# A change to a kernel

A Trainium2 kernel in Tile. Each change is traced through the code before it is run; then its result is given, and at the end why.

## The inputs

From the reference program:

~~~python
D_MODEL = 2048
BATCH = 1
SEQ = 256
DEPTH = 1
HEAD_DIM = 128
ATTN_GROUPS = ((128, 1), (512, 4), (2048, 16))
HEADS_PER_GROUP = 4
N_ATTN_HEADS = HEADS_PER_GROUP * len(ATTN_GROUPS)
ATTN_WIDTH = N_ATTN_HEADS * HEAD_DIM
ATTN_OUT_WIDTH = HEADS_PER_GROUP * HEAD_DIM
ROPE_THETA = 10000.0
POOL_WINDOWS = (2, 4, 8, 16)
POOL_GROUP_DIM = D_MODEL // 8
POOL_WIDTH = len(POOL_WINDOWS) * POOL_GROUP_DIM
N_MEM = 256
MEM_HEADS = 4
MEM_HEAD_DIM = D_MODEL // 8
MEM_WIDTH = MEM_HEADS * MEM_HEAD_DIM
N_BRANCHES = 3
IN_COLS = POOL_WIDTH + 3 * ATTN_WIDTH + MEM_WIDTH + N_BRANCHES * D_MODEL
D_FF = 5632
EPS = 1e-6
NEG = -1e30
kernel_name = "hybrid_gated_pool_dilated_mem_encoder"
_drawn_inputs = setup_inputs
def setup_inputs(seed: int = 0) -> dict:
    key = jax.random.key(seed)
    ks = iter(jax.random.split(key, 32))
    L = DEPTH
    def w(shape, fan_in):
        return jax.random.normal(next(ks), shape, jnp.float32) * fan_in ** -0.5
    def gain(shape):
        return 1.0 + 0.02 * jax.random.normal(next(ks), shape, jnp.float32)
    return {
        "x": jax.random.normal(next(ks), (BATCH, SEQ, D_MODEL), jnp.float32),
        "mem": jax.random.normal(next(ks), (BATCH, N_MEM, D_MODEL), jnp.float32),
        "positions": jnp.broadcast_to(jnp.arange(SEQ, dtype=jnp.int32), (BATCH, SEQ)),
        "ffn1_norm": gain((L, D_MODEL)),
        "ffn1_w_gate": w((L, D_MODEL, D_FF), D_MODEL),
        "ffn1_w_up": w((L, D_MODEL, D_FF), D_MODEL),
        "ffn1_w_down": w((L, D_FF, D_MODEL), D_FF),
        "mix_norm": gain((L, D_MODEL)),
        "w_in": w((L, D_MODEL, IN_COLS), D_MODEL),
        "b_gate": 0.01 * jax.random.normal(next(ks), (L, N_BRANCHES * D_MODEL), jnp.float32),
        "pool_w": w((L, len(POOL_WINDOWS), POOL_GROUP_DIM, POOL_GROUP_DIM), POOL_GROUP_DIM),
        "pool_scale": gain((L, POOL_WIDTH)),
        "mem_norm": gain((L, D_MODEL)),
        "w_mem_kv": w((L, D_MODEL, 2 * MEM_WIDTH), D_MODEL),
        "w_up_pool": w((L, POOL_WIDTH, D_MODEL), POOL_WIDTH),
        "w_up_attn": w((L, ATTN_OUT_WIDTH, D_MODEL), ATTN_OUT_WIDTH),
        "w_up_mem": w((L, MEM_WIDTH, D_MODEL), MEM_WIDTH),
        "w_out": w((L, D_MODEL, D_MODEL), D_MODEL),
        "ffn2_norm": gain((L, D_MODEL)),
        "ffn2_w_gate": w((L, D_MODEL, D_FF), D_MODEL),
        "ffn2_w_up": w((L, D_MODEL, D_FF), D_MODEL),
        "ffn2_w_down": w((L, D_FF, D_MODEL), D_FF),
        "final_norm": gain((D_MODEL,)),
    }
def setup_inputs(seed=0):
    import zlib
    import numpy as np
    out = dict(_drawn_inputs(seed))
    spreads = {}
    factors = {'ffn1_norm': 6.409,
     'mix_norm': 5.801,
     'b_gate': 35.837,
     'pool_scale': 20.088,
     'mem_norm': 35.058,
     'ffn2_norm': 25.261,
     'final_norm': 21.102}
    for name, (base, spread) in spreads.items():
        noise = np.random.default_rng([zlib.crc32(name.encode()), seed]).standard_normal(out[name].shape)
        drawn = base * np.exp(spread * noise) if base else spread * noise
        out[name] = __import__('jax').numpy.asarray(drawn.astype(out[name].dtype))
    for name, factor in factors.items():
        out[name] = (out[name] * factor).astype(out[name].dtype)
    return out
~~~

## The kernel

This version passes the check below.

~~~python
from contextlib import ExitStack
import numpy as np
import concourse.bass as bass
import concourse.tile as tile
from concourse import mybir
from concourse._compat import with_exitstack
F32 = mybir.dt.float32
F32R = mybir.dt.float32r
BF16 = mybir.dt.bfloat16
I32 = mybir.dt.int32
AF = mybir.ActivationFunctionType
ALU = mybir.AluOpType
AX = mybir.AxisListType
P = 128
S = 256
T = S // P
D = 2048
KB = D // P
DFF = 5632
CW = 512
NCH = D // CW
EPS = 1e-6
NEG = -1e30
HEADS = 4
GROUPS = ((128, 1), (512, 4), (2048, 16))
WINDOWS = (2, 4, 8, 16)
POOLW = 1024
ATTNW = 1536
MEMW = 1024
C_Q = POOLW
C_K = C_Q + ATTNW
C_V = C_K + ATTNW
C_M = C_V + ATTNW
C_G = C_M + MEMW
ROUND = 1.5 * 2.0 ** 23
ROUND_FAR = 1.5 * 2.0 ** 33
def turn_parts():
    from fractions import Fraction
    pi = Fraction(
        314159265358979323846264338327950288419716939937510582097494459230781640628620899,
        10 ** 80,
    )
    rest = 1 / (2 * pi)
    parts = []
    for bits in (14, 26, 38, 50, 62):
        n = int(rest * 2 ** bits)
        parts.append(float(n) / 2.0 ** bits)
        rest -= Fraction(n, 2 ** bits)
    return parts
@with_exitstack
def tile_encoder_layer(ctx: ExitStack, tc: tile.TileContext, a: dict, out: bass.AP):
    nc = tc.nc
    sb = ctx.enter_context(tc.tile_pool(name="sb", bufs=1))
    ps = ctx.enter_context(tc.tile_pool(name="ps", bufs=1, space=bass.MemoryType.PSUM))
    count = [0]
    def nm(s):
        count[0] += 1
        return f"{s}{count[0]}"
    def slot(shape, dtype=F32, name="slot"):
        return sb.tile(shape, dtype, tag="slot", bufs=14, name=nm(name))
    def lslot():
        return slot([P, 2, 4, S], F32R, "lhs")
    def tmp(shape, name="tmp"):
        return sb.tile(shape, F32, tag="tmp", bufs=4, name=nm(name))
    def small(shape, name="sm"):
        return sb.tile(shape, F32, tag="small", bufs=12, name=nm(name))
    def acc_tile():
        return ps.tile([P, T, CW], F32, tag="acc", bufs=2, name=nm("acc"))
    def bank(shape):
        return ps.tile(shape, F32, tag="bank", bufs=4, name=nm("bank"))
    def split(hi, lo, src, scale=None):
        if scale is None:
            nc.scalar.activation(hi, src, AF.Copy)
            nc.vector.tensor_sub(lo, src, hi.bitcast(F32))
        else:
            nc.scalar.activation(hi, src, AF.Copy, scale=scale)
            nc.vector.scalar_tensor_tensor(lo, src, scale, hi.bitcast(F32), op0=ALU.mult, op1=ALU.subtract)
    def weights(w, row, col, piece=4):
        wf = sb.tile([P, 4, CW], F32, tag="wf", bufs=3, name=nm("wf"))
        block = w[col // CW, row // CW].rearrange("p (k c) -> p k c", k=4)
        for k in range(0, 4, piece):
            nc.sync.dma_start(out=wf[:, k : k + piece], in_=block[:, k : k + piece])
        halves = []
        for j in range(0, 4, 2):
            wh = sb.tile([P, 2, CW], F32R, tag="wh", bufs=3, name=nm("wh"))
            wl = sb.tile([P, 2, CW], F32R, tag="wl", bufs=3, name=nm("wl"))
            for k in range(0, 2, min(piece, 2)):
                r = slice(k, k + min(piece, 2))
                split(wh[:, r], wl[:, r], wf[:, j + r.start : j + r.stop])
            halves.append((wh, wl))
        return halves
    later = []
    def flush():
        work = later[:]
        later.clear()
        for f in work:
            f()
    def gemm(lhs, w, row, col, before=None, piece=None, last=False):
        acc = acc_tile()
        n = 4 * len(lhs)
        order = []
        for kb in range(0, n, 4):
            order += [[(kb + k, t) for t in range(T)] for k in range(4)]
        if last:
            tail = sum(order[-4:], [])
            order = order[:-4] + [[x for x in tail if x[1] == t] for t in range(T)]
        W = {}
        for pairs in order:
            for kb, t in pairs:
                if kb // 4 not in W:
                    if before is not None:
                        before(kb // 4)
                    W[kb // 4] = weights(w, row + kb * P, col, piece(kb // 4) if piece else 4)
                if t == 0 and kb == min(4, n // 2):
                    flush()
                wh, wl = W[kb // 4][kb // 2 % 2]
                L = lhs[kb // 4]
                hi = L[:, 0, kb % 4, t * P : (t + 1) * P]
                lo = L[:, 1, kb % 4, t * P : (t + 1) * P]
                nc.tensor.matmul(acc[:, t], lo, wh[:, kb % 2], start=kb == 0, stop=False)
                nc.tensor.matmul(acc[:, t], hi, wh[:, kb % 2], start=False, stop=False)
                nc.tensor.matmul(acc[:, t], hi, wl[:, kb % 2], start=False, stop=kb == n - 1)
        return acc
    gains = sb.tile([P, 4 * KB + 8], F32, name="gains")
    nc.sync.dma_start(out=gains, in_=a["gains"])
    ident = sb.tile([P, P], F32, name="ident")
    g_ffn1, g_mix, g_mem, g_ffn2 = (gains[:, i * KB : (i + 1) * KB] for i in range(4))
    pool_scale = gains[:, 4 * KB :]
    X = sb.tile([P, T, D], F32, name="X")
    def chunk_lhs(L, src, n, gain, pieces=(4,), queue=None):
        xt = tmp([P, 4, S], "xt")
        k = 0
        for m in pieces:
            (queue or nc.scalar).dma_start(out=xt[:, k : k + m], in_=src[:, 4 * n + k : 4 * n + k + m, :])
            k += m
        for k in range(4):
            split(L[:, 0, k], L[:, 1, k], xt[:, k], gain[:, 4 * n + k : 4 * n + k + 1])
    def transpose_into(L, src, gain=None):
        for half in range(2):
            b = bank([P, 2, S])
            for k in range(2):
                for t in range(T):
                    c = (2 * half + k) * P
                    nc.tensor.transpose(b[:, k, t * P : (t + 1) * P], src[:, t, c : c + P], ident)
            if gain is None:
                split(L[:, 0, 2 * half : 2 * half + 2], L[:, 1, 2 * half : 2 * half + 2], b)
            else:
                for k in range(2):
                    j = 2 * half + k
                    split(L[:, 0, j], L[:, 1, j], b[:, k], gain[:, j : j + 1])
    def transposed(src, gain=None):
        L = lslot()
        later.append(lambda: transpose_into(L, src, gain))
        return L
    def sumsq(ssq, t, n, src):
        junk = sb.tile([P, CW], BF16, tag="junk", bufs=1, name=nm("junk"))
        nc.scalar.activation(junk, src, AF.Square, accum_out=ssq[:, t, n : n + 1])
    def rstd_of(ssq, nt=T):
        r = sb.tile([P, nt], F32, tag="rstd", bufs=3, name=nm("rstd"))
        v, q = small([P, nt]), small([P, nt])
        nc.vector.reduce_sum(v, ssq, axis=AX.X)
        nc.vector.tensor_scalar(v, v, 1.0 / D, EPS, op0=ALU.mult, op1=ALU.add)
        nc.scalar.activation(q, v, AF.Sqrt)
        nc.vector.reciprocal(r, q)
        nc.vector.tensor_mul(q, r, r)
        nc.vector.tensor_mul(q, q, v)
        nc.vector.tensor_scalar(q, q, -0.5, 1.5, op0=ALU.mult, op1=ALU.add)
        nc.vector.tensor_mul(r, r, q)
        return r
    def ssq_tile():
        return sb.tile([P, T, NCH], F32, tag="ssq", bufs=2, name=nm("ssq"))
    lhs1 = [lslot() for _ in range(NCH)]
    ssq1 = ssq_tile()
    rstd1 = []
    def load_x(n):
        chunk_lhs(lhs1[n], a["xT"], n, g_ffn1, (1, 1, 2) if n == 0 else (4,), nc.sync)
        if n == 1:
            for t in range(T):
                nc.scalar.dma_start(out=X[:, t], in_=a["x"][t * P : (t + 1) * P, :])
            nc.scalar.dma_start(out=ident, in_=a["ident"])
    def norm_x():
        for t in range(T):
            for n in range(NCH):
                sumsq(ssq1, t, n, X[:, t, n * CW : (n + 1) * CW])
        rstd1.append(rstd_of(ssq1))
    def ffn(lhs, rstd, w_gate, w_up, w_down, after_chunk, first=None, side=()):
        side = list(side)
        done = 0
        for part, chunks in enumerate(((0, 6), (6, 11))):
            hT = []
            for c in range(*chunks):
                first_kw = {}
                if c == 0 and first is not None:
                    first_kw = dict(before=first, piece=lambda k: 1 if k == 0 else 4)
                acc = gemm(lhs, w_gate, 0, c * CW, **first_kw)
                if c == 0 and first is not None:
                    norm_x()
                r = rstd[0]
                s = tmp([P, T, CW], "silu")
                for t in range(T):
                    nc.scalar.activation(s[:, t], acc[:, t], AF.Silu, scale=r[:, t : t + 1])
                if side:
                    later.append(side.pop(0))
                acc = gemm(lhs, w_up, 0, c * CW)
                for t in range(T):
                    nc.vector.scalar_tensor_tensor(
                        s[:, t], acc[:, t], r[:, t : t + 1], s[:, t], op0=ALU.mult, op1=ALU.mult
                    )
                hT.append(transposed(s))
                if side:
                    later.append(side.pop(0))
            for n in range(NCH):
                last = part == 1 and n == NCH - 1 and first is None
                acc = gemm(hT, w_down, done * CW, n * CW, last=last)
                for t in range(T):
                    xs = X[:, t, n * CW : (n + 1) * CW]
                    nc.vector.scalar_tensor_tensor(xs, acc[:, t], 0.5, xs, op0=ALU.mult, op1=ALU.add)
                    if part == 1:
                        after_chunk(n, t)
                if side:
                    later.append(side.pop(0))
            done = chunks[1]
        assert not side
    mask = sb.tile([P, T, 2 * S], F32, name="mask")
    rope = sb.tile([P, T, 2, P], F32, name="rope")
    H = 64
    def rope_pieces():
        freq = tmp([P, H], "freq")
        pos_i = sb.tile([P, T], I32, name="pos_i")
        pos = small([P, T], "pos")
        work = slot([P, 14, T * H], F32, "angle")
        hi_r = slot([P, T * H], F32R, "hi_r")
        whole = slot([P, 10, T * H], F32, "whole")
        ang, hi, lo, acc = work[:, 10], work[:, 11], work[:, 12], work[:, 13]
        prod = work[:, :10]
        def load():
            nc.scalar.dma_start(out=mask, in_=a["mask"])
            nc.scalar.dma_start(out=freq, in_=a["freq"])
            nc.scalar.dma_start(out=pos_i, in_=a["positions"])
        def angles():
            nc.vector.tensor_copy(pos, pos_i)
            for t in range(T):
                nc.vector.tensor_scalar(ang[:, t * H : (t + 1) * H], freq, pos[:, t : t + 1], None, op0=ALU.mult)
            nc.vector.tensor_copy(hi_r, ang)
            nc.vector.tensor_copy(hi, hi_r.bitcast(F32))
            nc.vector.tensor_sub(lo, ang, hi)
            for i, part in enumerate(turn_parts()):
                nc.vector.tensor_scalar(work[:, i], lo, part, None, op0=ALU.mult)
                nc.vector.tensor_scalar(work[:, 5 + i], hi, part, None, op0=ALU.mult)
        def within(m):
            nc.vector.tensor_scalar(whole, prod, m, -m, op0=ALU.add, op1=ALU.add)
            nc.vector.tensor_sub(prod, prod, whole)
        def wrap(x):
            nc.vector.tensor_scalar(whole[:, 0], x, ROUND, -ROUND, op0=ALU.add, op1=ALU.add)
            nc.vector.tensor_sub(x, x, whole[:, 0])
        def total():
            nc.vector.tensor_add(acc, work[:, 4], work[:, 9])
            wrap(acc)
            for i in (3, 8, 2, 7, 1, 6, 0, 5):
                nc.vector.tensor_add(acc, acc, work[:, i])
                wrap(acc)
        def tables():
            quarter = ang
            nc.vector.tensor_scalar_add(quarter, acc, 0.25)
            wrap(quarter)
            scale = float(np.float32(2 * np.pi))
            for t in range(T):
                c, s = quarter[:, t * H : (t + 1) * H], acc[:, t * H : (t + 1) * H]
                nc.scalar.activation(rope[:, t, 0, :H], c, AF.Sin, scale=scale)
                nc.scalar.activation(rope[:, t, 0, H:], c, AF.Sin, scale=scale)
                nc.scalar.activation(rope[:, t, 1, :H], s, AF.Sin, scale=-scale)
                nc.scalar.activation(rope[:, t, 1, H:], s, AF.Sin, scale=scale)
        return [load, angles, lambda: within(ROUND_FAR), lambda: within(ROUND), total, tables]
    mem_lhs_in = []
    mem_rstd = []
    def mem_pieces():
        ssq = ssq_tile()
        def squares(t):
            mt = slot([P, D], F32, "mem")
            nc.scalar.dma_start(out=mt, in_=a["mem"][t * P : (t + 1) * P, :])
            for n in range(NCH):
                sumsq(ssq, t, n, mt[:, n * CW : (n + 1) * CW])
            if t == T - 1:
                mem_rstd.append(rstd_of(ssq))
        def operand(n):
            L = lslot()
            chunk_lhs(L, a["memT"], n, g_mem)
            mem_lhs_in.append(L)
        return [lambda t=t: squares(t) for t in range(T)], [lambda n=n: operand(n) for n in range(NCH)]
    def idle():
        pass
    def side_work():
        mem_ssq, mem_ops = mem_pieces()
        pieces = rope_pieces()
        pieces = [idle] + pieces + [idle] + mem_ssq
        pieces += [idle] * (12 + NCH - len(pieces)) + [idle, idle]
        for f in mem_ops:
            pieces += [f, idle]
        return pieces
    lhs_mix = []
    ssq2 = ssq_tile()
    def after1(n, t):
        src = X[:, :, n * CW : (n + 1) * CW]
        sumsq(ssq2, t, n, src[:, t])
        if t == T - 1:
            lhs_mix.append(transposed(src, g_mix[:, 4 * n : 4 * n + 4]))
    ffn(
        lhs1, rstd1, a["ffn1_w_gate"], a["ffn1_w_up"], a["ffn1_w_down"], after1,
        first=load_x, side=side_work(),
    )
    rstd2 = rstd_of(ssq2)
    def to_columns(dst, src, nblk):
        for j0 in range(0, nblk, 2):
            b = bank([P, 2, S])
            for k in range(2):
                for t in range(T):
                    c = (j0 + k) * P
                    nc.tensor.transpose(b[:, k, t * P : (t + 1) * P], src[:, t, c : c + P], ident)
            nc.scalar.activation(dst[:, j0 : j0 + 2], b, AF.Copy)
    def scaled_copy(dst, acc, r):
        for t in range(T):
            nc.scalar.activation(dst[:, t], acc[:, t], AF.Copy, scale=r[:, t : t + 1])
    kmT = slot([P, 8, S], F32, "kmT")
    v_m = slot([P, T, MEMW], F32, "v_m")
    for n in range(4):
        acc = gemm(mem_lhs_in, a["w_mem_kv"], 0, n * CW)
        if n < 2:
            s = tmp([P, T, CW], "km")
            scaled_copy(s, acc, mem_rstd[0])
            later.append(lambda n=n, s=s: to_columns(kmT[:, 4 * n : 4 * n + 4], s, 4))
        else:
            scaled_copy(v_m[:, :, (n - 2) * CW : (n - 1) * CW], acc, mem_rstd[0])
    w_in = a["w_in"]
    band = slot([P, 4, T, S], F32R, "band")
    band_f = slot([P, 4, T, S], F32, "band_f")
    nc.scalar.dma_start(out=band_f, in_=a["band"])
    for g in range(4):
        nc.scalar.activation(band[:, g], band_f[:, g], AF.Copy)
    pool_lhs = [lslot(), lslot()]
    def pooling(n, u):
        inv = tmp([P, 2, S], "inv")
        nc.scalar.dma_start(out=inv, in_=a["inv_count"][:, 2 * n : 2 * n + 2, :])
        pw_f = tmp([P, 4, S], "pool_w")
        nc.scalar.dma_start(
            out=pw_f, in_=a["pool_w"][2 * n : 2 * n + 2].rearrange("g (k p) d -> p (g k) d", p=P)
        )
        pw = lslot()
        split(pw[:, 0], pw[:, 1], pw_f)
        pooled = lslot()
        for g in range(2):
            b = bank([P, 2, S])
            for cb in range(2):
                c = (2 * g + cb) * P
                for kb in range(T):
                    for part in (1, 0):
                        nc.tensor.matmul(
                            b[:, cb], u[:, part, kb, c : c + P], band[:, 2 * n + g, kb],
                            start=kb == 0 and part == 1, stop=kb == T - 1 and part == 0,
                        )
            m = tmp([P, 2, S], "mean")
            nc.vector.tensor_mul(m, b, inv[:, g].unsqueeze(1).to_broadcast([P, 2, S]))
            r = slice(2 * g, 2 * g + 2)
            split(pooled[:, 0, r], pooled[:, 1, r], m)
        L = pool_lhs[n]
        for g in range(2):
            b = bank([P, 2, S])
            for db in range(2):
                for cb in range(2):
                    j = 2 * g + cb
                    c = slice(db * P, (db + 1) * P)
                    for x, y in ((1, 0), (0, 0), (0, 1)):
                        nc.tensor.matmul(
                            b[:, db], pw[:, x, j, c], pooled[:, y, j],
                            start=cb == 0 and x == 1, stop=cb == 1 and y == 1,
                        )
            for db in range(2):
                j = 2 * g + db
                s = pool_scale[:, 4 * n + j : 4 * n + j + 1]
                split(L[:, 0, j], L[:, 1, j], b[:, db], s)
    for n in range(2):
        acc = gemm(lhs_mix, w_in, 0, n * CW)
        u = slot([P, 2, T, CW], F32R, "u")
        for t in range(T):
            split(u[:, 0, t], u[:, 1, t], acc[:, t], rstd2[:, t : t + 1])
        later.append(lambda n=n, u=u: pooling(n, u))
    qmT = slot([P, 8, S], F32, "qmT")
    for n in range(2):
        acc = gemm(lhs_mix, w_in, 0, C_M + n * CW)
        s = tmp([P, T, CW], "qm")
        scaled_copy(s, acc, rstd2)
        later.append(lambda n=n, s=s: to_columns(qmT[:, 4 * n : 4 * n + 4], s, 4))
    mem_lhs = [lslot(), lslot()]
    def mem_head(h):
        b = bank([P, T, S])
        for t in range(T):
            for db in range(2):
                j = 2 * h + db
                nc.tensor.matmul(b[:, t], qmT[:, j, t * P : (t + 1) * P], kmT[:, j], start=db == 0, stop=db == 1)
        mx, den = small([P, T]), small([P, T])
        scale = 256 ** -0.5
        nc.vector.reduce_max(mx, b, axis=AX.X)
        nc.vector.tensor_scalar(mx, mx, -scale, None, op0=ALU.mult)
        p = tmp([P, T, S], "pm")
        for t in range(T):
            nc.scalar.activation(
                p[:, t], b[:, t], AF.Exp, bias=mx[:, t : t + 1], scale=scale, accum_out=den[:, t : t + 1]
            )
        nc.vector.reciprocal(den, den)
        for t in range(T):
            nc.vector.tensor_scalar(p[:, t], p[:, t], den[:, t : t + 1], None, op0=ALU.mult)
        return p
    def mem_values(h, p):
        pT = tmp([P, 2, S], "pmT")
        to_columns(pT, p, 2)
        b = bank([P, 2, S])
        for db in range(2):
            for mb in range(2):
                c = h * 256 + db * P
                nc.tensor.matmul(b[:, db], v_m[:, mb, c : c + P], pT[:, mb], start=mb == 0, stop=mb == 1)
        L = mem_lhs[h // 2]
        j = 2 * (h % 2)
        split(L[:, 0, j : j + 2], L[:, 1, j : j + 2], b)
    merged = [slot([P, T, 2 * CW], F32, "merged") for _ in range(2)]
    def merged_chunk(n):
        return merged[n // 2][:, :, (n % 2) * CW : (n % 2 + 1) * CW]
    def gated(i, n, lhs, w_up, first, beside=None):
        bg = sb.tile([P, CW], F32, tag="bg", bufs=2, name=nm("bg"))
        nc.scalar.dma_start(
            out=bg, in_=a["b_gate"][:, i * D + n * CW : i * D + (n + 1) * CW].partition_broadcast(P)
        )
        acc = gemm(lhs_mix, w_in, 0, C_G + i * D + n * CW)
        g = tmp([P, T, CW], "gate")
        for t in range(T):
            nc.vector.scalar_tensor_tensor(
                g[:, t], acc[:, t], rstd2[:, t : t + 1], bg, op0=ALU.mult, op1=ALU.add
            )
        nc.scalar.activation(g, g, AF.Sigmoid)
        if beside is not None:
            later.append(beside)
        acc = gemm(lhs, w_up, 0, n * CW)
        m = merged_chunk(n)
        for t in range(T):
            if first:
                nc.vector.tensor_mul(m[:, t], acc[:, t], g[:, t])
            else:
                nc.vector.tensor_mul(g[:, t], acc[:, t], g[:, t])
                nc.vector.tensor_add(m[:, t], m[:, t], g[:, t])
    for n in range(NCH):
        probs = []
        later.append(lambda h=n, probs=probs: probs.append(mem_head(h)))
        gated(0, n, pool_lhs, a["w_up_pool"], True, lambda h=n, probs=probs: mem_values(h, probs[0]))
    for t in range(T):
        nc.vector.tensor_scalar(rope[:, t], rope[:, t], rstd2[:, t : t + 1], None, op0=ALU.mult)
    qkT = [slot([P, 2, HEADS, S], F32, "qkT") for _ in GROUPS]
    v01 = slot([P, 2, T, CW], F32, "v01")
    values = [v01[:, 0], v01[:, 1], slot([P, T, CW], F32, "v2")]
    for g in range(3):
        for sel, c0 in enumerate((C_Q, C_K)):
            acc = gemm(lhs_mix, w_in, 0, c0 + g * CW)
            r = tmp([P, T, CW], "rot")
            s = tmp([P, T, CW], "swap")
            for t in range(T):
                src = acc[:, t].rearrange("p (h d) -> p h d", h=HEADS)
                rt = r[:, t].rearrange("p (h d) -> p h d", h=HEADS)
                st = s[:, t].rearrange("p (h d) -> p h d", h=HEADS)
                cos, sin = rope[:, t, 0], rope[:, t, 1]
                nc.vector.tensor_mul(rt, src, cos.unsqueeze(1).to_broadcast([P, HEADS, P]))
                nc.vector.tensor_mul(
                    st[:, :, :H], src[:, :, H:], sin[:, :H].unsqueeze(1).to_broadcast([P, HEADS, H])
                )
                nc.vector.tensor_mul(
                    st[:, :, H:], src[:, :, :H], sin[:, H:].unsqueeze(1).to_broadcast([P, HEADS, H])
                )
                nc.vector.tensor_add(r[:, t], r[:, t], s[:, t])
            later.append(lambda g=g, sel=sel, r=r: to_columns(qkT[g][:, sel], r, 4))
        acc = gemm(lhs_mix, w_in, 0, C_V + g * CW)
        scaled_copy(values[g], acc, rstd2)
    attn_lhs = [lslot()]
    def scores(h):
        p = tmp([P, T, 2 * S], "p")
        for t in range(T):
            b = bank([P, 2 * S])
            blk = slice(t * P, (t + 1) * P)
            nc.tensor.matmul(b[:, :S], qkT[0][:, 0, h, blk], qkT[0][:, 1, h], start=True, stop=True)
            for g in (1, 2):
                c = S + (g - 1) * P
                nc.tensor.matmul(
                    b[:, c : c + P], qkT[g][:, 0, h, blk], qkT[g][:, 1, h, blk], start=True, stop=True
                )
            nc.vector.tensor_add(p[:, t], b, mask[:, t])
        mx, den = small([P, T]), small([P, T])
        scale = 128 ** -0.5
        nc.vector.reduce_max(mx, p, axis=AX.X)
        nc.vector.tensor_scalar(mx, mx, -scale, None, op0=ALU.mult)
        for t in range(T):
            nc.scalar.activation(
                p[:, t], p[:, t], AF.Exp, bias=mx[:, t : t + 1], scale=scale, accum_out=den[:, t : t + 1]
            )
        nc.vector.reciprocal(den, den)
        for t in range(T):
            nc.vector.tensor_scalar(p[:, t], p[:, t], den[:, t : t + 1], None, op0=ALU.mult)
        return p
    def mix_values(h, p):
        pT = tmp([P, 4, S], "pT")
        to_columns(pT, p, 4)
        b = bank([P, S])
        cols = slice(h * P, (h + 1) * P)
        for mb in range(T):
            nc.tensor.matmul(b, values[0][:, mb, cols], pT[:, mb], start=mb == 0, stop=False)
        for g in (1, 2):
            for t in range(T):
                blk = slice(t * P, (t + 1) * P)
                nc.tensor.matmul(
                    b[:, blk], values[g][:, t, cols], pT[:, 1 + g, blk], start=False, stop=g == 2 and t == T - 1
                )
        split(attn_lhs[0][:, 0, h], attn_lhs[0][:, 1, h], b)
    for n in range(NCH):
        probs = []
        later.append(lambda h=n, probs=probs: probs.append(scores(h)))
        gated(2, n, mem_lhs, a["w_up_mem"], False, lambda h=n, probs=probs: mix_values(h, probs[0]))
    merged_lhs = []
    for n in range(NCH):
        gated(1, n, attn_lhs, a["w_up_attn"], False)
        merged_lhs.append(transposed(merged_chunk(n)))
    lhs3 = []
    ssq3 = ssq_tile()
    for n in range(NCH):
        acc = gemm(merged_lhs, a["w_out"], 0, n * CW)
        xs = X[:, :, n * CW : (n + 1) * CW]
        for t in range(T):
            nc.vector.tensor_add(xs[:, t], acc[:, t], xs[:, t])
            sumsq(ssq3, t, n, xs[:, t])
        lhs3.append(transposed(xs, g_ffn2[:, 4 * n : 4 * n + 4]))
    rstd3 = rstd_of(ssq3)
    ssq4 = ssq_tile()
    gf = slot([P, D], F32, "gf")
    XG = [slot([P, D], F32, "xg") for _ in range(T)]
    def after2(n, t):
        c = slice(n * CW, (n + 1) * CW)
        if n == 0 and t == 0:
            nc.scalar.dma_start(out=gf, in_=a["final_norm"].partition_broadcast(P))
        sumsq(ssq4, t, n, X[:, t, c])
        nc.vector.tensor_mul(XG[t][:, c], X[:, t, c], gf[:, c])
        if n == NCH - 1:
            r = rstd_of(ssq4[:, t : t + 1], 1)
            cut = D // 2
            nc.vector.tensor_scalar(XG[t][:, :cut], XG[t][:, :cut], r, None, op0=ALU.mult)
            nc.sync.dma_start(out=out[t * P : (t + 1) * P, :cut], in_=XG[t][:, :cut])
            nc.scalar.activation(XG[t][:, cut:], XG[t][:, cut:], AF.Copy, scale=r)
            nc.scalar.dma_start(out=out[t * P : (t + 1) * P, cut:], in_=XG[t][:, cut:])
    ffn(lhs3, [rstd3], a["ffn2_w_gate"], a["ffn2_w_up"], a["ffn2_w_down"], after2)
_MATRICES = [
    "ffn1_w_gate", "ffn1_w_up", "ffn1_w_down", "w_in", "w_mem_kv",
    "w_up_pool", "w_up_attn", "w_up_mem", "w_out", "ffn2_w_gate", "ffn2_w_up", "ffn2_w_down",
]
def _token_order():
    r = np.arange(16).reshape(4, 4).T.reshape(-1)
    return (r[:, None] + 16 * np.arange(S // 16)).reshape(-1)
def _constants():
    i = _token_order()
    blocks = i.reshape(T, P)
    near = np.abs(blocks[:, :, None] - i) <= GROUPS[0][0] // 2
    apart = blocks[:, :, None] - blocks[:, None, :]
    keep = np.concatenate([near] + [apart % dil == 0 for _, dil in GROUPS[1:]], axis=2)
    mask = np.where(keep, 0.0, NEG).astype(np.float32).transpose(1, 0, 2)
    bands, counts = [], []
    for w in WINDOWS:
        lo, hi = np.clip(i - w // 2, 0, S), np.clip(i + w // 2 + 1, 0, S)
        inside = (i[:, None] >= lo) & (i[:, None] < hi)
        bands.append(inside - (hi - lo) * np.eye(S))
        counts.append(hi - lo)
    band = np.stack(bands).astype(np.float32).reshape(4, T, P, S).transpose(2, 0, 1, 3)
    inv = np.float32(1) / np.stack(counts).astype(np.float32)
    freq = np.float32(10000.0) ** (-np.arange(64, dtype=np.float32) / np.float32(64))
    return {
        "ident": np.eye(P, dtype=np.float32),
        "mask": mask,
        "band": band,
        "inv_count": np.broadcast_to(inv, (P, 4, S)),
        "freq": np.broadcast_to(freq.astype(np.float32), (P, 64)),
    }
def kernel(**inputs):
    import concourse.bacc as _bacc
    from concourse.bass_utils import run_bass_kernel_spmd as _run
    i = {k: np.asarray(v) for k, v in inputs.items()}
    order = _token_order()
    x = i["x"][0][order]
    def columns(v):
        return v.reshape(-1, P).T
    def blocks(v):
        return v.reshape(S, KB, P).transpose(2, 1, 0)
    def tiles(w):
        k, n = w.shape
        w = w.reshape(k // CW, 4, P, n // CW, CW).transpose(3, 0, 2, 1, 4)
        return w.reshape(n // CW, k // CW, P, 4 * CW)
    arrays = {
        "x": x,
        "xT": blocks(x),
        "mem": i["mem"][0],
        "memT": blocks(i["mem"][0]),
        "positions": i["positions"][0][order].reshape(T, P).T,
        "gains": np.concatenate(
            [columns(i[k][0]) for k in ("ffn1_norm", "mix_norm", "mem_norm", "ffn2_norm", "pool_scale")], axis=1
        ),
        "final_norm": i["final_norm"].reshape(1, D),
    }
    for k in _MATRICES:
        arrays[k] = tiles(i[k][0])
    arrays["b_gate"] = i["b_gate"]
    arrays["pool_w"] = i["pool_w"][0]
    arrays.update(_constants())
    arrays = {f"in_{k}": np.ascontiguousarray(v) for k, v in arrays.items()}
    nc = _bacc.Bacc("TRN2", target_bir_lowering=False, num_devices=1)
    args = {
        k[3:]: nc.dram_tensor(k, v.shape, mybir.dt.from_np(v.dtype), kind="ExternalInput").ap()
        for k, v in arrays.items()
    }
    out = nc.dram_tensor("out", (S, D), F32, kind="ExternalOutput").ap()
    with tile.TileContext(nc) as tc:
        tile_encoder_layer(tc, args, out)
    r = _run(nc, [arrays], core_ids=[0])
    y = np.empty((1, S, D), np.float32)
    y[0, order] = r.results[0]["out"]
    return y
~~~

## The check

Each version is built for the chip and then run in the instruction-level simulator with its race detector on. The run must end, and the outputs must be finite and agree with the reference within bounds. A version can fail by a data race, a semaphore race, a deadlock, NaN or inf, wrong values, a read of memory that it has not written, or a refusal by the build. The simulator fills memory that was never written with NaN and refuses most reads of bytes that still belong to an earlier tile. Tile gives a tile its slot at its first write; tiles of one tag take their slots in the order in which the code first writes them, while other ready work may be reordered; a deadlock over slots is found when the kernel is built.

## Change 1, to the kernel above

~~~diff
--- before.py
+++ after.py
@@ -60,8 +60,10 @@
         return sb.tile(shape, dtype, tag="slot", bufs=14, name=nm(name))
     def lslot():
         return slot([P, 2, 4, S], F32R, "lhs")
-    def tmp(shape, name="tmp"):
-        return sb.tile(shape, F32, tag="tmp", bufs=4, name=nm(name))
+    def tmp(shape, name="tmp", dtype=F32):
+        return sb.tile(shape, dtype, tag="tmp", bufs=4, name=nm(name))
+    def half_tmp(shape, dtype, name):
+        return sb.tile(shape, dtype, tag="half", bufs=2, name=nm(name))
     def small(shape, name="sm"):
         return sb.tile(shape, F32, tag="small", bufs=12, name=nm(name))
     def acc_tile():
@@ -90,13 +92,19 @@
             halves.append((wh, wl))
         return halves
     later = []
+    pending = set()
+    def pop(n):
+        for _ in range(min(n, len(later))):
+            later.pop(0)()
     def flush():
-        work = later[:]
-        later.clear()
-        for f in work:
-            f()
+        while later:
+            later.pop(0)()
     def gemm(lhs, w, row, col, before=None, piece=None, last=False):
-        acc = acc_tile()
+        if last:
+            parts = [bank([P, CW]) for _ in range(T)]
+        else:
+            acc = acc_tile()
+            parts = [acc[:, t] for t in range(T)]
         n = 4 * len(lhs)
         order = []
         for kb in range(0, n, 4):
@@ -111,19 +119,20 @@
                     if before is not None:
                         before(kb // 4)
                     W[kb // 4] = weights(w, row + kb * P, col, piece(kb // 4) if piece else 4)
-                if t == 0 and kb == min(4, n // 2):
+                L = lhs[kb // 4]
+                if t == 0 and kb % 4 == 0 and id(L) in pending:
                     flush()
+                if t == 0 and kb % 2 == 0 and kb:
+                    pop(2)
                 wh, wl = W[kb // 4][kb // 2 % 2]
-                L = lhs[kb // 4]
                 hi = L[:, 0, kb % 4, t * P : (t + 1) * P]
                 lo = L[:, 1, kb % 4, t * P : (t + 1) * P]
-                nc.tensor.matmul(acc[:, t], lo, wh[:, kb % 2], start=kb == 0, stop=False)
-                nc.tensor.matmul(acc[:, t], hi, wh[:, kb % 2], start=False, stop=False)
-                nc.tensor.matmul(acc[:, t], hi, wl[:, kb % 2], start=False, stop=kb == n - 1)
-        return acc
+                nc.tensor.matmul(parts[t], lo, wh[:, kb % 2], start=kb == 0, stop=False)
+                nc.tensor.matmul(parts[t], hi, wh[:, kb % 2], start=False, stop=False)
+                nc.tensor.matmul(parts[t], hi, wl[:, kb % 2], start=False, stop=kb == n - 1)
+        return parts
     gains = sb.tile([P, 4 * KB + 8], F32, name="gains")
     nc.sync.dma_start(out=gains, in_=a["gains"])
-    ident = sb.tile([P, P], F32, name="ident")
     g_ffn1, g_mix, g_mem, g_ffn2 = (gains[:, i * KB : (i + 1) * KB] for i in range(4))
     pool_scale = gains[:, 4 * KB :]
     X = sb.tile([P, T, D], F32, name="X")
@@ -135,22 +144,28 @@
             k += m
         for k in range(4):
             split(L[:, 0, k], L[:, 1, k], xt[:, k], gain[:, 4 * n + k : 4 * n + k + 1])
-    def transpose_into(L, src, gain=None):
-        for half in range(2):
-            b = bank([P, 2, S])
-            for k in range(2):
-                for t in range(T):
-                    c = (2 * half + k) * P
-                    nc.tensor.transpose(b[:, k, t * P : (t + 1) * P], src[:, t, c : c + P], ident)
-            if gain is None:
-                split(L[:, 0, 2 * half : 2 * half + 2], L[:, 1, 2 * half : 2 * half + 2], b)
-            else:
-                for k in range(2):
-                    j = 2 * half + k
-                    split(L[:, 0, j], L[:, 1, j], b[:, k], gain[:, j : j + 1])
+    def turn_pieces(dst, src):
+        to = dst.rearrange("p k (t i c) -> p t k i c", t=T, c=32)
+        frm = src.rearrange("p t (k j c) -> p t k j c", j=4, c=32)
+        def piece(i):
+            for j in range(4):
+                nc.vector.transpose(to[32 * j : 32 * j + 32, :, :, i], frm[32 * i : 32 * i + 32, :, :, j])
+        return [lambda i=i: piece(i) for i in range(4)]
     def transposed(src, gain=None):
         L = lslot()
-        later.append(lambda: transpose_into(L, src, gain))
+        pending.add(id(L))
+        y = tmp([P, 4, S], "turned")
+        def split_piece(half):
+            r = slice(2 * half, 2 * half + 2)
+            if gain is None:
+                split(L[:, 0, r], L[:, 1, r], y[:, r])
+            else:
+                for j in range(2 * half, 2 * half + 2):
+                    split(L[:, 0, j], L[:, 1, j], y[:, j], gain[:, j : j + 1])
+            if half:
+                pending.discard(id(L))
+        later.extend(turn_pieces(y, src))
+        later.extend(lambda half=half: split_piece(half) for half in range(2))
         return L
     def sumsq(ssq, t, n, src):
         junk = sb.tile([P, CW], BF16, tag="junk", bufs=1, name=nm("junk"))
@@ -174,10 +189,9 @@
     rstd1 = []
     def load_x(n):
         chunk_lhs(lhs1[n], a["xT"], n, g_ffn1, (1, 1, 2) if n == 0 else (4,), nc.sync)
-        if n == 1:
-            for t in range(T):
-                nc.scalar.dma_start(out=X[:, t], in_=a["x"][t * P : (t + 1) * P, :])
-            nc.scalar.dma_start(out=ident, in_=a["ident"])
+        if n == 3:
+            for t in range(T):
+                nc.sync.dma_start(out=X[:, t], in_=a["x"][t * P : (t + 1) * P, :])
     def norm_x():
         for t in range(T):
             for n in range(NCH):
@@ -198,13 +212,13 @@
                 r = rstd[0]
                 s = tmp([P, T, CW], "silu")
                 for t in range(T):
-                    nc.scalar.activation(s[:, t], acc[:, t], AF.Silu, scale=r[:, t : t + 1])
+                    nc.scalar.activation(s[:, t], acc[t], AF.Silu, scale=r[:, t : t + 1])
                 if side:
                     later.append(side.pop(0))
                 acc = gemm(lhs, w_up, 0, c * CW)
                 for t in range(T):
                     nc.vector.scalar_tensor_tensor(
-                        s[:, t], acc[:, t], r[:, t : t + 1], s[:, t], op0=ALU.mult, op1=ALU.mult
+                        s[:, t], acc[t], r[:, t : t + 1], s[:, t], op0=ALU.mult, op1=ALU.mult
                     )
                 hT.append(transposed(s))
                 if side:
@@ -214,7 +228,7 @@
                 acc = gemm(hT, w_down, done * CW, n * CW, last=last)
                 for t in range(T):
                     xs = X[:, t, n * CW : (n + 1) * CW]
-                    nc.vector.scalar_tensor_tensor(xs, acc[:, t], 0.5, xs, op0=ALU.mult, op1=ALU.add)
+                    nc.vector.scalar_tensor_tensor(xs, acc[t], 0.5, xs, op0=ALU.mult, op1=ALU.add)
                     if part == 1:
                         after_chunk(n, t)
                 if side:
@@ -309,33 +323,87 @@
         first=load_x, side=side_work(),
     )
     rstd2 = rstd_of(ssq2)
-    def to_columns(dst, src, nblk):
-        for j0 in range(0, nblk, 2):
+    def scaled_copy(dst, acc, r):
+        for t in range(T):
+            nc.scalar.activation(dst[:, t], acc[t], AF.Copy, scale=r[:, t : t + 1])
+    w_in = a["w_in"]
+    mem_lhs = [lslot() for _ in range(2)]
+    THREE = ((1, 0), (0, 0), (0, 1))
+    def mem_head(qT, kT, v, h):
+        state = {}
+        def scores():
+            b = bank([P, T, S])
+            for t in range(T):
+                for db in range(2):
+                    j = 2 * h + db
+                    for x, y in THREE:
+                        nc.tensor.matmul(
+                            b[:, t], qT[:, x, j, t * P : (t + 1) * P], kT[:, y, j],
+                            start=db == 0 and x == 1, stop=db == 1 and y == 1,
+                        )
+            mx, den = small([P, T]), small([P, T])
+            scale = 256 ** -0.5
+            nc.vector.reduce_max(mx, b, axis=AX.X)
+            nc.vector.tensor_scalar(mx, mx, -scale, None, op0=ALU.mult)
+            p = half_tmp([P, T, S], F32, "pm")
+            for t in range(T):
+                nc.scalar.activation(
+                    p[:, t], b[:, t], AF.Exp, bias=mx[:, t : t + 1], scale=scale, accum_out=den[:, t : t + 1]
+                )
+            nc.vector.reciprocal(den, den)
+            for t in range(T):
+                nc.vector.tensor_scalar(p[:, t], p[:, t], den[:, t : t + 1], None, op0=ALU.mult)
+            state["p"] = p
+        def turn(i):
+            if i == 0:
+                state["y"] = half_tmp([P, 2, S], F32, "pmT")
+                state["turn"] = turn_pieces(state["y"], state["p"])
+            state["turn"][i]()
+        def values(L):
+            y = state["y"]
+            pT = tmp([P, 2, 2, S], "pTs", F32R)
+            split(pT[:, 0], pT[:, 1], y)
             b = bank([P, 2, S])
-            for k in range(2):
-                for t in range(T):
-                    c = (j0 + k) * P
-                    nc.tensor.transpose(b[:, k, t * P : (t + 1) * P], src[:, t, c : c + P], ident)
-            nc.scalar.activation(dst[:, j0 : j0 + 2], b, AF.Copy)
-    def scaled_copy(dst, acc, r):
-        for t in range(T):
-            nc.scalar.activation(dst[:, t], acc[:, t], AF.Copy, scale=r[:, t : t + 1])
-    kmT = slot([P, 8, S], F32, "kmT")
-    v_m = slot([P, T, MEMW], F32, "v_m")
-    for n in range(4):
+            for db in range(2):
+                c = h * 2 * P + db * P
+                for mb in range(2):
+                    for x, z in THREE:
+                        nc.tensor.matmul(
+                            b[:, db], v[:, x, mb, c : c + P], pT[:, z, mb],
+                            start=mb == 0 and x == 1, stop=mb == 1 and z == 1,
+                        )
+            j = 2 * h
+            split(L[:, 0, j : j + 2], L[:, 1, j : j + 2], b)
+        return scores, turn, values
+    for n in range(2):
         acc = gemm(mem_lhs_in, a["w_mem_kv"], 0, n * CW)
-        if n < 2:
-            s = tmp([P, T, CW], "km")
-            scaled_copy(s, acc, mem_rstd[0])
-            later.append(lambda n=n, s=s: to_columns(kmT[:, 4 * n : 4 * n + 4], s, 4))
-        else:
-            scaled_copy(v_m[:, :, (n - 2) * CW : (n - 1) * CW], acc, mem_rstd[0])
-    w_in = a["w_in"]
+        s = tmp([P, T, CW], "km")
+        scaled_copy(s, acc, mem_rstd[0])
+        kT = transposed(s)
+        acc = gemm(mem_lhs_in, a["w_mem_kv"], 0, MEMW + n * CW)
+        v = slot([P, 2, T, CW], F32R, "vm")
+        for t in range(T):
+            split(v[:, 0, t], v[:, 1, t], acc[t], mem_rstd[0][:, t : t + 1])
+        acc = gemm(lhs_mix, w_in, 0, C_M + n * CW)
+        s = tmp([P, T, CW], "qm")
+        scaled_copy(s, acc, rstd2)
+        qT = transposed(s)
+        pending.add(id(mem_lhs[n]))
+        heads = [mem_head(qT, kT, v, h) for h in range(2)]
+        turns = [[lambda i=i, turn=turn: turn(i) for i in range(4)] for _, turn, _ in heads]
+        values = [lambda values=values, n=n: values(mem_lhs[n]) for _, _, values in heads]
+        later.append(heads[0][0])
+        later.extend(turns[0])
+        later.extend([heads[1][0], values[0]])
+        later.extend(turns[1])
+        later.append(values[1])
+        later.append(lambda n=n: pending.discard(id(mem_lhs[n])))
     band = slot([P, 4, T, S], F32R, "band")
     band_f = slot([P, 4, T, S], F32, "band_f")
     nc.scalar.dma_start(out=band_f, in_=a["band"])
-    for g in range(4):
-        nc.scalar.activation(band[:, g], band_f[:, g], AF.Copy)
+    def convert_band(g):
+        nc.scalar.activation(band[:, g : g + 2], band_f[:, g : g + 2], AF.Copy)
+    later.extend(lambda g=g: convert_band(g) for g in (0, 2))
     pool_lhs = [lslot(), lslot()]
     def pooling(n, u):
         inv = tmp([P, 2, S], "inv")
@@ -368,7 +436,7 @@
                 for cb in range(2):
                     j = 2 * g + cb
                     c = slice(db * P, (db + 1) * P)
-                    for x, y in ((1, 0), (0, 0), (0, 1)):
+                    for x, y in THREE:
                         nc.tensor.matmul(
                             b[:, db], pw[:, x, j, c], pooled[:, y, j],
                             start=cb == 0 and x == 1, stop=cb == 1 and y == 1,
@@ -378,48 +446,13 @@
                 s = pool_scale[:, 4 * n + j : 4 * n + j + 1]
                 split(L[:, 0, j], L[:, 1, j], b[:, db], s)
     for n in range(2):
+        pending.add(id(pool_lhs[n]))
         acc = gemm(lhs_mix, w_in, 0, n * CW)
         u = slot([P, 2, T, CW], F32R, "u")
         for t in range(T):
-            split(u[:, 0, t], u[:, 1, t], acc[:, t], rstd2[:, t : t + 1])
+            split(u[:, 0, t], u[:, 1, t], acc[t], rstd2[:, t : t + 1])
         later.append(lambda n=n, u=u: pooling(n, u))
-    qmT = slot([P, 8, S], F32, "qmT")
-    for n in range(2):
-        acc = gemm(lhs_mix, w_in, 0, C_M + n * CW)
-        s = tmp([P, T, CW], "qm")
-        scaled_copy(s, acc, rstd2)
-        later.append(lambda n=n, s=s: to_columns(qmT[:, 4 * n : 4 * n + 4], s, 4))
-    mem_lhs = [lslot(), lslot()]
-    def mem_head(h):
-        b = bank([P, T, S])
-        for t in range(T):
-            for db in range(2):
-                j = 2 * h + db
-                nc.tensor.matmul(b[:, t], qmT[:, j, t * P : (t + 1) * P], kmT[:, j], start=db == 0, stop=db == 1)
-        mx, den = small([P, T]), small([P, T])
-        scale = 256 ** -0.5
-        nc.vector.reduce_max(mx, b, axis=AX.X)
-        nc.vector.tensor_scalar(mx, mx, -scale, None, op0=ALU.mult)
-        p = tmp([P, T, S], "pm")
-        for t in range(T):
-            nc.scalar.activation(
-                p[:, t], b[:, t], AF.Exp, bias=mx[:, t : t + 1], scale=scale, accum_out=den[:, t : t + 1]
-            )
-        nc.vector.reciprocal(den, den)
-        for t in range(T):
-            nc.vector.tensor_scalar(p[:, t], p[:, t], den[:, t : t + 1], None, op0=ALU.mult)
-        return p
-    def mem_values(h, p):
-        pT = tmp([P, 2, S], "pmT")
-        to_columns(pT, p, 2)
-        b = bank([P, 2, S])
-        for db in range(2):
-            for mb in range(2):
-                c = h * 256 + db * P
-                nc.tensor.matmul(b[:, db], v_m[:, mb, c : c + P], pT[:, mb], start=mb == 0, stop=mb == 1)
-        L = mem_lhs[h // 2]
-        j = 2 * (h % 2)
-        split(L[:, 0, j : j + 2], L[:, 1, j : j + 2], b)
+        later.append(lambda n=n: pending.discard(id(pool_lhs[n])))
     merged = [slot([P, T, 2 * CW], F32, "merged") for _ in range(2)]
     def merged_chunk(n):
         return merged[n // 2][:, :, (n % 2) * CW : (n % 2 + 1) * CW]
@@ -432,7 +465,7 @@
         g = tmp([P, T, CW], "gate")
         for t in range(T):
             nc.vector.scalar_tensor_tensor(
-                g[:, t], acc[:, t], rstd2[:, t : t + 1], bg, op0=ALU.mult, op1=ALU.add
+                g[:, t], acc[t], rstd2[:, t : t + 1], bg, op0=ALU.mult, op1=ALU.add
             )
         nc.scalar.activation(g, g, AF.Sigmoid)
         if beside is not None:
@@ -441,14 +474,12 @@
         m = merged_chunk(n)
         for t in range(T):
             if first:
-                nc.vector.tensor_mul(m[:, t], acc[:, t], g[:, t])
+                nc.vector.tensor_mul(m[:, t], acc[t], g[:, t])
             else:
-                nc.vector.tensor_mul(g[:, t], acc[:, t], g[:, t])
+                nc.vector.tensor_mul(g[:, t], acc[t], g[:, t])
                 nc.vector.tensor_add(m[:, t], m[:, t], g[:, t])
     for n in range(NCH):
-        probs = []
-        later.append(lambda h=n, probs=probs: probs.append(mem_head(h)))
-        gated(0, n, pool_lhs, a["w_up_pool"], True, lambda h=n, probs=probs: mem_values(h, probs[0]))
+        gated(0, n, pool_lhs, a["w_up_pool"], True)
     for t in range(T):
         nc.vector.tensor_scalar(rope[:, t], rope[:, t], rstd2[:, t : t + 1], None, op0=ALU.mult)
     qkT = [slot([P, 2, HEADS, S], F32, "qkT") for _ in GROUPS]
@@ -460,7 +491,7 @@
             r = tmp([P, T, CW], "rot")
             s = tmp([P, T, CW], "swap")
             for t in range(T):
-                src = acc[:, t].rearrange("p (h d) -> p h d", h=HEADS)
+                src = acc[t].rearrange("p (h d) -> p h d", h=HEADS)
                 rt = r[:, t].rearrange("p (h d) -> p h d", h=HEADS)
                 st = s[:, t].rearrange("p (h d) -> p h d", h=HEADS)
                 cos, sin = rope[:, t, 0], rope[:, t, 1]
@@ -472,11 +503,11 @@
                     st[:, :, H:], src[:, :, :H], sin[:, H:].unsqueeze(1).to_broadcast([P, HEADS, H])
                 )
                 nc.vector.tensor_add(r[:, t], r[:, t], s[:, t])
-            later.append(lambda g=g, sel=sel, r=r: to_columns(qkT[g][:, sel], r, 4))
+            later.extend(turn_pieces(qkT[g][:, sel], r))
         acc = gemm(lhs_mix, w_in, 0, C_V + g * CW)
         scaled_copy(values[g], acc, rstd2)
     attn_lhs = [lslot()]
-    def scores(h):
+    def scores(h, state):
         p = tmp([P, T, 2 * S], "p")
         for t in range(T):
             b = bank([P, 2 * S])
@@ -499,10 +530,9 @@
         nc.vector.reciprocal(den, den)
         for t in range(T):
             nc.vector.tensor_scalar(p[:, t], p[:, t], den[:, t : t + 1], None, op0=ALU.mult)
-        return p
-    def mix_values(h, p):
-        pT = tmp([P, 4, S], "pT")
-        to_columns(pT, p, 4)
+        state["pT"] = tmp([P, 4, S], "pT")
+        state["turn"] = turn_pieces(state["pT"], p)
+    def mix_values(h, pT):
         b = bank([P, S])
         cols = slice(h * P, (h + 1) * P)
         for mb in range(T):
@@ -515,9 +545,12 @@
                 )
         split(attn_lhs[0][:, 0, h], attn_lhs[0][:, 1, h], b)
     for n in range(NCH):
-        probs = []
-        later.append(lambda h=n, probs=probs: probs.append(scores(h)))
-        gated(2, n, mem_lhs, a["w_up_mem"], False, lambda h=n, probs=probs: mix_values(h, probs[0]))
+        state = {}
+        later.append(lambda h=n, state=state: scores(h, state))
+        later.extend(lambda i=i, state=state: state["turn"][i]() for i in range(4))
+        gated(2, n, mem_lhs, a["w_up_mem"], False, lambda h=n, state=state: mix_values(h, state["pT"]))
+    pending.add(id(attn_lhs[0]))
+    later.append(lambda: pending.discard(id(attn_lhs[0])))
     merged_lhs = []
     for n in range(NCH):
         gated(1, n, attn_lhs, a["w_up_attn"], False)
@@ -528,7 +561,7 @@
         acc = gemm(merged_lhs, a["w_out"], 0, n * CW)
         xs = X[:, :, n * CW : (n + 1) * CW]
         for t in range(T):
-            nc.vector.tensor_add(xs[:, t], acc[:, t], xs[:, t])
+            nc.vector.tensor_add(xs[:, t], acc[t], xs[:, t])
             sumsq(ssq3, t, n, xs[:, t])
         lhs3.append(transposed(xs, g_ffn2[:, 4 * n : 4 * n + 4]))
     rstd3 = rstd_of(ssq3)
@@ -573,7 +606,6 @@
     inv = np.float32(1) / np.stack(counts).astype(np.float32)
     freq = np.float32(10000.0) ** (-np.arange(64, dtype=np.float32) / np.float32(64))
     return {
-        "ident": np.eye(P, dtype=np.float32),
         "mask": mask,
         "band": band,
         "inv_count": np.broadcast_to(inv, (P, 4, S)),
~~~

### Trace

1. Hunks in order.
- `tmp` gains a dtype. New tag `half` has 2 bufs.
- `later` is drained by `pop(2)` at even kb>0, and by `flush` when `id(L)` is in `pending`.
- `gemm` returns `parts`: two slices of `acc`, or two `bank` tiles when `last`.
- `ident` and the PE transposes are gone. `turn_pieces` issues 16 `nc.vector.transpose` calls as four closures.
- `transposed` adds tmp tile `y` and six queued closures.
- X loads move to `n == 3` on sync.
- Consumers read `acc[t]`.
- The memory heads are rebuilt per pair, with F32R splits for q, k, v and pT.
- Band conversion is queued. `mem_lhs` and `pool_lhs` are guarded by `pending`.
- `qkT` and attention's `pT` are filled by DVE turns.
- The `ident` input is dropped.

2. Does SBUF still fit? In bytes per partition: slot 14×8192=114688; tmp 16384 (131072); wf 24576 (155648); wh and wl 12288 each (180224); X 16384 (196608); mask 4096, rope 2048 (202752); gains 288 (203040); bg 4096 (207136); junk 1024 (208160). Padded to 32 B: small 384, rstd 96, ssq 64, pos_i 32 (208736). New `half` is 2×2048, giving 212832. The Trainium skill's SBUF page gives 224−16, about 208 KiB. It fits with almost nothing left; keeping ident's 512 would not. PSUM: acc 2×2 banks plus bank 4 makes eight.

3. Is the turn's index map right? `to` is [p,t,k,i,c] over `dst[p,k,(t i c)]`; `frm` is [p,t,k,j,c]. The call writes `to[32j.., :, :, i]` ([32,2,K,32]) from `frm[32i.., :, :, j]`, same shape. Each 32×32 block gives dst[32j+c', k, t·128+32i+c''] = src[32i+c'', t, k·128+32j+c']. Four i by four j covers all 128 partitions and every column. K is 4 for CW-wide sources and 2 for `p` of width 256. The VectorE page allows 32×32 blocks in SBUF, and every source and destination is SBUF: s, X, merged, r, p. There is one tensor input, so the two-input quadrant hang does not arise. The Trainium skill does not say whether three free dimensions are accepted; each pattern holds a partition and three element steps, within the 4-D layout.

4. Can a gemm read an operand before its closures ran? A four-block gemm has n=16 and pops at kb=2,4,...,14, so 14 items. FFN puts six transposition closures plus one side closure before a gate gemm, so they finish by kb=8. A down gemm whose newest hT is pending reads it at kb=20 (part 0) or 16 (part 1), well after. If it were still pending, `id(L) in pending` would flush first. The ids cannot be recycled early, since closures hold L until the discard.

5. `mem_lhs_in` has no pending mark and its length is taken at the call. Side slots: 16 in part 0, 14 in part 1. Pieces: 1+6+1+2=10, six idles to 16, two more to 18, then eight, making 26. The operands sit at 18, 20, 22, 24; the last is queued after the c=10 gate gemm and popped in its up gemm. All four exist before the `w_mem_kv` gemm, and `mem_rstd` was appended at index 9.

6. Memory head queue. After `qT` for n=0 the queue holds 6+1+4+2+4+1+1=19. The next K gemm pops 14: qT, scores0, turns0, scores1, values0, turns1[0]. The V gemm pops five left and kT's six. Does `half` with two slots block? p0 takes A, y0 takes B, p0 ends after turn 3, p1 takes A, values0 ends y0, y1 takes B. Never three.

7. Head arithmetic: head h of pair n uses j=2h+db in qT/kT, v columns h·256+db·128 from weight column 1024+512n, and `mem_lhs[n]` rows 2h, as the old h//2 and h%2. THREE starts on x==1 with index 0 and stops on second index 1 with the last block. The second region's start clears the bank's bits, but the first region is already complete, and clearing leaves data.

8. tmp, four slots. FFN: s, y, and at most freq or xt: three. Memory: s_km1 beside pTs or y. Pooling: inv, pw_f or m. q/k: r, s. Attention: p and pT, then pT and gate. At no first write are four older tiles still needed.

9. slot, fourteen. FFN1 part 0: lhs1 4, up to 3 hT beside 3 rope tiles, later 6 hT. Part 1: 4+5+4=13. Down gemms: 5 hT, 4 mem, 3 mix. Memory n=0: 4+4+kT+vm+qT+mem_lhs=12; n=0's three end before kT of n=1 is written. Pool: mix 4, mem 2, band, band_f, u, pw, pooled, pool_lhs=12. Before attention: mix 4, mem 2, merged 2, qkT 3, v 2, then attn_lhs makes exactly 14. merged_lhs comes after mem and qkT end. FFN2's gf and XG come with at most 5 hT. No cycle forms.

10. FIFO covers the other producers: `convert_band` precedes `pooling`; the last q/k turns are popped in the V gemm before `scores`; turns precede `mix_values`, queued after the gate gemm drained them. `mix_values` for h=3 is popped at kb=2 of the mem_lhs gemm (n=8), before `attn_lhs` is read. `state["turn"]` is looked up at call time, after scores set it.

11. `last`: order's tail runs t=0 over kb 16..19, then t=1; start at kb==0 and stop at kb==19 hold per bank. Two bank tiles stay live and no FFN2 closure uses that tag. Both halves of wh stay live, two of three. X loads at n==3 precede `norm_x`. No remaining line names `ident`, `to_columns` or `transpose_into`.

12. Precision: the three-term product drops only lo·lo, as in the other gemms; the transposes move fp32 unchanged.

13. Weighing: no fault was found. The riskiest new access is the vector transpose across quadrants into `y`, closed by the 16-block coverage in `turn_pieces` and the queue order before `split_piece`. Remaining doubt lies in the very thin SBUF margin and in the builder accepting the multi-dimensional transpose. The forecast is a pass.

Verdict before the run: it passes the check (chance of passing: 82 in 100).

### Result

The version passed the check.

## Why change 1 passed

A near version was refused by the build:

~~~text
AssertionError: matmul output partition dimension mismatch: expected 128 (lhsT free dimension), but got 2
  line 650, in kernel: tile_encoder_layer(tc, args, out)
  line 321, in tile_encoder_layer: ffn(
  line 209, in ffn: acc = gemm(lhs, w_gate, 0, c * CW, **first_kw)
  line 130, in gemm: nc.tensor.matmul(parts[t], lo, wh[:, kb % 2], start=kb == 0, stop=False)
~~~

From that version to this one:

~~~diff
--- before.py
+++ after.py
@@ -62,5 +62,5 @@
         return slot([P, 2, 4, S], F32R, "lhs")
     def tmp(shape, name="tmp", dtype=F32):
-        return sb.tile(shape, dtype, tag="tmp", bufs=5, name=nm(name))
+        return sb.tile(shape, dtype, tag="tmp", bufs=4, name=nm(name))
     def half_tmp(shape, dtype, name):
         return sb.tile(shape, dtype, tag="half", bufs=2, name=nm(name))
@@ -105,5 +105,5 @@
         else:
             acc = acc_tile()
-            parts = [acc[t] for t in range(T)]
+            parts = [acc[:, t] for t in range(T)]
         n = 4 * len(lhs)
         order = []
@@ -354,8 +354,9 @@
             for t in range(T):
                 nc.vector.tensor_scalar(p[:, t], p[:, t], den[:, t : t + 1], None, op0=ALU.mult)
-            y = half_tmp([P, 2, S], F32, "pmT")
-            state["y"] = y
-            state["turn"] = turn_pieces(y, p)
+            state["p"] = p
         def turn(i):
+            if i == 0:
+                state["y"] = half_tmp([P, 2, S], F32, "pmT")
+                state["turn"] = turn_pieces(state["y"], state["p"])
             state["turn"][i]()
         def values(L):
@@ -390,10 +391,11 @@
         pending.add(id(mem_lhs[n]))
         heads = [mem_head(qT, kT, v, h) for h in range(2)]
-        for scores, _, _ in heads:
-            later.append(scores)
-        for _, turn, _ in heads:
-            later.extend(lambda i=i, turn=turn: turn(i) for i in range(4))
-        for _, _, values in heads:
-            later.append(lambda values=values, n=n: values(mem_lhs[n]))
+        turns = [[lambda i=i, turn=turn: turn(i) for i in range(4)] for _, turn, _ in heads]
+        values = [lambda values=values, n=n: values(mem_lhs[n]) for _, _, values in heads]
+        later.append(heads[0][0])
+        later.extend(turns[0])
+        later.extend([heads[1][0], values[0]])
+        later.extend(turns[1])
+        later.append(values[1])
         later.append(lambda n=n: pending.discard(id(mem_lhs[n])))
     band = slot([P, 4, T, S], F32R, "band")
~~~

The near version broke at the new `parts` list. `acc_tile()` returns `[P, T, CW]`, that is [128, 2, 512], so the token-block axis is dim 1. `parts = [acc[:, t] for t in range(T)]` keeps dim 0 and gives each matmul a [128, 512] output, one 2 KiB bank. The `lhsT` slice `L[:, 0, kb % 4, t * P : (t + 1) * P]` has 128 free columns, so the output needs 128 partitions.

The near version wrote `acc[t]` there. That drops the partition axis and leaves [2, 512], and the build stopped at the first `gemm` of `ffn`: "expected 128 (lhsT free dimension), but got 2". The deciding rule comes from the message; the skill's SBUF page agrees that an engine operand takes its partitions from dim 0 alone. Consumers may write `acc[t]`, because there `acc` is the returned Python list, whether its items are `acc[:, t]` views or `bank([P, CW])` tiles. The kernel before the change sliced `acc[:, t]` at each use, which protected it.

The two versions also differ in lines that this message does not test, so what follows about them is inferred from the code. A fifth `tmp` slot would bring the SBUF sum to 216928 bytes, over the about 208 KiB. With both `scores` queued before the first turn, the two `p` tiles would hold both `half` slots when the first `y` needs one, and the first `p` ends only after the turns that write that `y`. In the version that passed, the turn's 16 blocks cover each destination, the SBUF sum is 212832 bytes of about 208 KiB, and step 6 shows at most two live `half` tiles.

The trace in hindsight. The forecast was right. Step 3 with the queue counts of steps 4, 6 and 10 decided it: block coverage, then producers popped before their readers. Recounted, 14 pops per four-block gemm, 19 queued items, 26 side pieces in 30 places and 14 slots before attention all hold. The gap is that step 1 only named "two slices of `acc`", and step 11 checked the start and stop of the `last` banks; no step tested which axis `parts` indexes. The pass settles the two open doubts for the build and simulator: the multi-dimensional `nc.vector.transpose` is accepted and the SBUF sum of 212832 bytes fits. The chip was not run.

To carry over. When a change replaces uses of a PSUM tile by a list of per-block views, check at the line that builds the list that dim 0 is kept and equals the free size of `lhsT`; the same text `acc[t]` is right on the list and wrong on the tile.
